# A change to a kernel

A Trainium2 kernel in Tile for eight cores. Each change is traced through the code before it is run; then its result is given, and at the end why.

## The inputs

From the reference program:

~~~python
D_MODEL = 1024
BATCH = 1
SEQ = 256
DEPTH = 1
D_MIX = D_MODEL
CONV_WIDTH = D_MIX // 2
CONV_GROUPS = 8
CONV_K = 3
GLA_WIDTH = D_MIX - CONV_WIDTH
GLA_HEADS = 4
GLA_DV = GLA_WIDTH // GLA_HEADS
GLA_DK = GLA_DV // 2
GLA_RANK = 16
GLA_NORMALIZER = 16.0
GLA_CHUNK = 64
N_EXPERTS = 32
TOP_K = 4
D_FF = D_MODEL
SWIGLU_LIMIT = 7.0
SWIGLU_ALPHA = 1.702
MOE_BLOCK = 256
RMS_EPS = 1e-5
D_IN = 3 * CONV_WIDTH + 2 * GLA_HEADS * GLA_DK + 2 * GLA_WIDTH + GLA_RANK
kernel_name = "hybrid_conv_gla_moe_block"
_drawn_inputs = setup_float32
def setup_float32(seed: int = 0) -> dict:
    key = jax.random.key(0)
    ks = jax.random.split(key, 17)
    f32 = jnp.float32
    def nrm(k, shape, scale):
        return jax.random.normal(k, shape, f32) * scale
    return {
        "x": nrm(ks[0], (BATCH, SEQ, D_MODEL), 1.0),
        "norm_mix_g": 1.0 + nrm(ks[1], (DEPTH, D_MODEL), 0.02),
        "w_in": nrm(ks[2], (DEPTH, D_MODEL, D_IN), D_MODEL ** -0.5),
        "conv_w": nrm(ks[3], (DEPTH, CONV_K, CONV_WIDTH), CONV_K ** -0.5),
        "w_gk_up": nrm(ks[4], (DEPTH, GLA_RANK, GLA_HEADS * GLA_DK), GLA_RANK ** -0.5),
        "b_gk_up": nrm(ks[5], (DEPTH, GLA_HEADS * GLA_DK), 0.1),
        "gla_norm_g": 1.0 + nrm(ks[6], (DEPTH, GLA_DV), 0.02),
        "w_out": nrm(ks[7], (DEPTH, D_MIX, D_MODEL), D_MIX ** -0.5),
        "norm_ffn_g": 1.0 + nrm(ks[8], (DEPTH, D_MODEL), 0.02),
        "w_router": nrm(ks[9], (DEPTH, D_MODEL, N_EXPERTS), D_MODEL ** -0.5),
        "b_router": nrm(ks[10], (DEPTH, N_EXPERTS), 0.01),
        "w_gate_up": nrm(ks[11], (DEPTH, N_EXPERTS, D_MODEL, 2 * D_FF), D_MODEL ** -0.5),
        "b_gate_up": nrm(ks[12], (DEPTH, N_EXPERTS, 2 * D_FF), 0.02),
        "w_down": nrm(ks[13], (DEPTH, N_EXPERTS, D_FF, D_MODEL), D_FF ** -0.5),
        "b_down": nrm(ks[14], (DEPTH, N_EXPERTS, D_MODEL), 0.02),
        "norm_final_g": 1.0 + nrm(ks[15], (D_MODEL,), 0.02),
    }
def setup_float32(seed=0):
    import zlib
    import numpy as np
    out = dict(_drawn_inputs(seed))
    spreads = {}
    factors = {'gla_norm_g': 3.248,
     'b_router': 2.917,
     'b_gate_up': 6.225,
     'b_down': 7.204,
     'norm_final_g': 2.868}
    for name, (base, spread) in spreads.items():
        noise = np.random.default_rng([zlib.crc32(name.encode()), seed]).standard_normal(out[name].shape)
        drawn = base * np.exp(spread * noise) if base else spread * noise
        out[name] = jnp.asarray(drawn.astype(out[name].dtype))
    for name, factor in factors.items():
        out[name] = (out[name] * factor).astype(out[name].dtype)
    return out
def setup_inputs():
    return {k: jnp.asarray(v).astype(jnp.bfloat16) for k, v in setup_float32(0).items()}
~~~

## The kernel

This version passes the check below.

~~~python
import math
from concourse import mybir
import concourse.bass as bass
FH = mybir.dt.float16
BF = mybir.dt.bfloat16
F32 = mybir.dt.float32
U32 = mybir.dt.uint32
ALU = mybir.AluOpType
ACT = mybir.ActivationFunctionType
AX = mybir.AxisListType
EPS = 1e-5
GROUPS = [list(range(8))]
C = 64
SIG7 = 1.0 / (1.0 + math.exp(-7.0 * 1.702))
def input_shard_spec():
    r8 = ("core_a", "core_b", "hbm")
    return {
        "conv_w": (None, None, ("core_a", "core_b")),
        "w_gk_up": (None, None, ("core_a", "core_b")),
        "b_gk_up": (None, ("core_a", "core_b")),
        "w_gate_up": (None, r8, None, None),
        "b_gate_up": (None, r8, None),
        "w_down": (None, r8, None, None),
        "b_down": (None, r8, None),
    }
def kernel(tc, ins, outs):
    nc = tc.nc
    V, S, PE, G = nc.vector, nc.scalar, nc.tensor, nc.gpsimd
    pid = nc.sync.partition_id()
    pid_a = nc.scalar.partition_id()
    pid_v = nc.vector.partition_id()
    pid_t = nc.tensor.partition_id()
    blk, odd = pid // 2, pid % 2
    blk_a, odd_a = pid_a // 2, pid_a % 2
    x_d = ins["x"][0]
    out_d = outs[0][0]
    def dep(a, b):
        tc.add_manual_dep(a.ins, b.ins.name, mybir.DependencyInfo(mybir.DependencyClass.Sync, mybir.DependencyReason.DATA), reason="pace")
    def order(a, b):
        tc.add_manual_dep(a.ins, b.ins.name, mybir.DependencyInfo(mybir.DependencyClass.NoSync, mybir.DependencyReason.DATA), reason="order")
    with tc.sbuf_pool(name="sb", bufs=1) as sb, tc.sbuf_pool(name="wgu", bufs=27) as wgup, \
         tc.sbuf_pool(name="wk", bufs=2) as wk, tc.psum_pool(name="ps", bufs=8) as psp:
        def T(name, shape, dt=F32, tag=None):
            return sb.tile(shape, dt, name=name, tag=tag or name)
        def ps(shape, dt=F32):
            return psp.tile(shape, dt, name="ps", tag="ps")
        S.preload_act_table_set("natural_log_exp_and_others")
        ones_b = T("ones_b", [128, 512], BF)
        V.memset(ones_b[:], 1.0)
        ones_f = T("ones_f", [128, 128])
        G.memset(ones_f[:], 1.0)
        ident_f = T("ident_f", [128, 128])
        G.affine_select(out=ident_f[:], in_=ones_f[:], pattern=[[-1, 128]], compare_op=ALU.is_equal, fill=0.0, base=0, channel_multiplier=1)
        identh = T("identh", [128, 128], FH)
        V.tensor_copy(identh[:], ident_f[:])
        ident = T("ident", [128, 128], BF)
        V.tensor_copy(ident[:], ident_f[:])
        ident8 = T("ident8", [128, 128], BF)
        V.tensor_scalar(ident8[:], ident_f[:], 0.125, None, ALU.mult)
        epst = T("epst", [128, 1])
        V.memset(epst[:], EPS)
        x_sb = T("x_sb", [128, 2, 1024], BF, "s0")
        vecA = T("vecA", [8, 128], BF)
        nc.sync.dma_start(out=x_sb[:, 0, :], in_=x_d[0:128, :])
        S.dma_start(out=x_sb[:, 1, :], in_=x_d[128:256, :])
        S.dma_start(out=vecA[:], in_=ins["norm_mix_g"][0].rearrange("(a p) -> a p", p=128))
        wi = T("wi", [128, 8, 400], BF, "s2")
        wv = ins["w_in"][0].rearrange("(a p) c -> p a c", p=128)
        def ldw(eng, dst, n, off):
            return eng.dma_start(out=wi[:, :, dst:dst + n], in_=wv[:, :, off if isinstance(off, slice) else bass.ds(off, n)])
        ldw(S, 384, 16, slice(3072, 3088))
        ldw(nc.sync, 64, 64, 128 * blk + 64 + odd * (1728 - 64 * blk))
        ldw(nc.sync, 128, 128, 512 + 128 * blk + 1536 * odd)
        ldw(S, 0, 64, 128 * blk_a + odd_a * (1536 - 64 * blk_a))
        ldw(nc.sync, 256, 128, 1024 + 128 * blk + 1536 * odd)
        wup_b = T("wup_b", [17, 64], BF)
        G.dma_start(out=wup_b[0:16, :], in_=ins["w_gk_up"][0])
        G.dma_start(out=wup_b[16:17, :], in_=ins["b_gk_up"][:, :])
        vecB = T("vecB", [32, 128], BF)
        G.memset(vecB[:], 0.0)
        G.dma_start(out=vecB[16:19, :], in_=ins["conv_w"][0])
        G.dma_start(out=vecB[19:20, :], in_=ins["gla_norm_g"][:, :])
        wo = T("wo", [128, 1024], BF)
        nc.sync.dma_start(out=wo[:], in_=ins["w_out"][0][bass.ds(128 * blk + 512 * odd, 128), :])
        wr_b = T("wr_b", [128, 8, 32], BF)
        nc.sync.dma_start(out=wr_b[:], in_=ins["w_router"][0].rearrange("(p a) c -> p a c", p=128))
        gff_b = T("gff_b", [128, 8], BF)
        nc.sync.dma_start(out=gff_b[:], in_=ins["norm_ffn_g"][0].rearrange("(p a) -> p a", p=128))
        brb = T("brb", [32, 32], BF)
        grow = T("grow", [2, 1024], BF)
        bgu = T("bgu", [4, 2048], BF)
        bd = T("bd", [4, 1024], BF)
        G.dma_start(out=brb[:], in_=ins["b_router"][:, :].to_broadcast([32, 32]))
        G.dma_start(out=grow[0:1, :], in_=ins["norm_ffn_g"][:, :])
        G.dma_start(out=grow[1:2, :], in_=ins["norm_final_g"][:].unsqueeze(0))
        G.dma_start(out=bgu[:], in_=ins["b_gate_up"][0])
        G.dma_start(out=bd[:], in_=ins["b_down"][0])
        wgu, wd = [], []
        stream = []
        def wload(out, in_, back=4):
            d = nc.sync.dma_start(out=out, in_=in_)
            if len(stream) >= back:
                dep(d, stream[-back])
            stream.append(d)
        for e in range(4):
            src = ins["w_gate_up"][0, e].rearrange("(a p) c -> p a c", p=128)
            wgu.append([])
            for dt in range(8):
                t = wgup.tile([128, 2048], BF, name="wt", tag="wt")
                for h in range(2):
                    wload(t[:, h * 1024:(h + 1) * 1024], src[:, dt, h * 1024:(h + 1) * 1024])
                wgu[e].append(t)
        for c in range(4):
            wd.append([wgup.tile([128, 8, 256], BF, name="wt", tag="wt") for _ in range(4)])
            for st in range(2):
                final = c == 3 and st == 1
                for lo, hi in ((0, 4), (4, 6), (6, 8)) if final else ((0, 4), (4, 8)):
                    for e in (2 * st, 2 * st + 1):
                        src = ins["w_down"][0, e].rearrange("(a p) c -> p a c", p=128)
                        wload(wd[c][e][:, lo:hi, :], src[:, lo:hi, c * 256:(c + 1) * 256], 4 if hi < 8 or not final else 6)
        mhalf = T("mhalf", [32, 1])
        V.memset(mhalf[:], -0.5)
        mc = T("mc", [128, 128])
        G.affine_select(out=mc[:], in_=ones_f[:], pattern=[[1, 128]], compare_op=ALU.is_ge, fill=0.0, base=0, channel_multiplier=-1)
        G.memset(mc[0:64, 64:128], 0.0)
        mc16 = T("mc16", [128, 128])
        G.tensor_scalar(mc16[:], mc[:], 1.0 / 16, None, ALU.mult)
        ms16 = T("ms16", [128, 128])
        G.affine_select(out=ms16[:], in_=ones_f[:], pattern=[[-1, 128]], compare_op=ALU.is_gt, fill=0.0, base=0, channel_multiplier=1)
        G.memset(ms16[64:128, 0:64], 0.0)
        G.tensor_scalar(ms16[:], ms16[:], 1.0 / 16, None, ALU.mult)
        lp = T("lp", [128, 128], BF)
        G.affine_select(out=lp[:], in_=ones_b[:, 0:128], pattern=[[1, 128]], compare_op=ALU.is_gt, fill=0.0, base=0, channel_multiplier=-1)
        io_s = T("io_s", [128, 256])
        G.iota(io_s[:], pattern=[[1, 256]], base=0, channel_multiplier=0, allow_small_or_imprecise_dtypes=True)
        ek_f = T("ek_f", [128, 16])
        V.tensor_reduce(ek_f[:], ident_f[:].rearrange("k (r m) -> k m r", r=8), axis=AX.X, op=ALU.add)
        ej = T("ej", [128, 2, 32], BF)
        G.memset(ej[:], 0.0)
        for j in range(2):
            V.tensor_copy(ej[:, j, 16 * j:16 * j + 16], ek_f[:])
        def warm(n, after=None):
            t = ps([128, 512])
            for _ in range(n):
                m = PE.matmul(t[:], ones_b[:, 0:128], ones_b[:], start=True, stop=True)
                if after is not None:
                    order(m, after)
                after = m
            return after
        wm = warm(20)
        ss = T("ss", [128, 2])
        junk = T("junk", [128, 1024], BF)
        junk2 = T("junk2", [128, 1024], BF, "s3")
        S.activation(junk[:], x_sb[:, 0, :], ACT.Square, accum_out=ss[:, 0:1])
        V.scalar_tensor_tensor(junk2[:], x_sb[:, 1, :], 1.0, x_sb[:, 1, :], ALU.mult, ALU.mult, accum_out=ss[:, 1:2])
        rstd = T("rstd", [128, 2])
        xn = T("xn", [128, 2, 1024], FH, "s1b")
        S.activation(rstd[:], ss[:], ACT.Ln, scale=1.0 / 1024, bias=epst[:])
        S.activation(rstd[:], rstd[:], ACT.Exp, scale=-0.5)
        for j in range(2):
            V.tensor_scalar(xn[:, j, :], x_sb[:, j, :], rstd[:, j:j + 1], None, ALU.mult)
        va_ps = ps([128, 8], BF)
        PE.transpose(va_ps[:], vecA[:], ident[0:8, 0:8])
        gmix = T("gmix", [128, 8])
        V.tensor_copy(gmix[:], va_ps[:])
        hT = T("hT", [128, 8, 256], FH, "s1")
        last = None
        for q in range(4):
            xt_ps = ps([128, 2, 256], FH)
            for k in range(2):
                dt = 2 * q + k
                for j in range(2):
                    last = PE.transpose(xt_ps[:, k, j * 128:(j + 1) * 128], xn[:, j, dt * 128:(dt + 1) * 128], identh[:])
                if k == 0:
                    V.tensor_scalar(hT[:, dt, :], xt_ps[:, k, :], gmix[:, dt:dt + 1], None, ALU.mult)
                else:
                    S.activation(hT[:, dt, :], xt_ps[:, k, :], ACT.Copy, scale=gmix[:, dt:dt + 1])
        vec_ps = ps([128, 32], BF)
        PE.transpose(vec_ps[:], vecB[:], ident[0:32, 0:32])
        vecT = T("vecT", [128, 32])
        V.tensor_copy(vecT[:], vec_ps[:])
        side = T("side", [128, 2, 4])
        G.memset(side[:, 0, :], 1.0)
        G.memset(side[:, 1, :], 0.0)
        G.memset(side[:, 0, 3:4], 0.0)
        G.memset(side[:, 1, 3:4], 1.0)
        vm = T("vm", [128, 4])
        V.tensor_tensor(vm[:].unsqueeze(1), vecT[:, 16:20].unsqueeze(1), side[:, bass.ds(pid_v % 2, 1), :], ALU.mult)
        mxw = T("mxw", [128, 12, 256], F32, "mx")
        mxn = iter(range(12))
        def M():
            return mxw[:, next(mxn), :]
        def proj(c0, m):
            p = ps([128, 256])
            for dt in range(8):
                PE.matmul(p[0:m, :], wi[:, dt, c0:c0 + m], hT[:, dt, :], start=dt == 0, stop=dt == 7)
            return p
        gk_ps = proj(384, 16)
        gkl = T("gkl", [32, 256])
        V.memset(gkl[:], 1.0)
        V.tensor_copy(gkl[0:16, :], gk_ps[0:16, :])
        wup = T("wup", [17, 64])
        V.tensor_copy(wup[:], wup_b[:])
        gg_ps = ps([128, 2, 64])
        for j in range(2):
            PE.matmul(gg_ps[:, j, :], gkl[0:17, j * 128:(j + 1) * 128], wup[:], start=True, stop=True)
        la_a = T("la_a", [128, 2, 64])
        S.activation(la_a[:], gg_ps[:], ACT.Abs)
        la_m = T("la_m", [128, 2, 64])
        V.tensor_scalar(la_m[:], gg_ps[:], 0.0, None, ALU.min)
        S.activation(la_a[:], la_a[:], ACT.Exp, scale=-1.0)
        S.activation(la_a[:], la_a[:], ACT.Ln, bias=1.0)
        la = T("la", [128, 2, 128])
        G.memset(la[:], 0.0)
        V.tensor_tensor(la[:, :, 0:64], la_m[:], la_a[:], ALU.subtract)
        kt = T("kt", [128, 2, 64])
        vt = T("vt", [128, 2, 128])
        for j in range(2):
            p = ps([128, 192])
            for dt in range(8):
                PE.matmul(p[:], hT[:, dt, j * 128:(j + 1) * 128], wi[:, dt, 64:256], start=dt == 0, stop=dt == 7)
            S.copy(kt[:, j, :], p[:, 0:64])
            V.tensor_copy(vt[:, j, :], p[:, 64:192])
        bT_ps = ps([128, 256])
        br_ps = ps([128, 2, 64])
        for j in range(2):
            PE.matmul(bT_ps[:, j * 128:(j + 1) * 128], la[:, j, :], mc16[:], start=True, stop=True)
            PE.matmul(br_ps[:, j, :], ms16[:], la[:, j, 0:64], start=True, stop=True)
        eb, enb, er = M(), M(), T("er", [128, 2, 64])
        S.activation(er[:], br_ps[:], ACT.Exp)
        S.activation(eb, bT_ps[:], ACT.Exp)
        S.activation(enb, bT_ps[:], ACT.Exp, scale=-1.0)
        kx = T("kx", [128, 2, 2, 128], F32, "hx")
        G.memset(kx[:], 0.0)
        for c in range(2):
            r = slice(64 * c, 64 * c + 64)
            G.tensor_tensor(kx[r, :, c, 0:64], kt[r], er[r], ALU.mult)
        p1 = proj(0, 128)
        pk = proj(64, 64)
        lo = slice(0, 64)
        qd, kd = T("qd", [128, 256], F32, "selg"), T("kd", [128, 256], F32, "sel")
        G.memset(qd[:], 0.0)
        G.memset(kd[:], 0.0)
        V.scalar_tensor_tensor(qd[lo, :], p1[lo, :], 0.125, eb[lo, :], ALU.mult, ALU.mult)
        V.tensor_tensor(kd[lo, :], pk[lo, :], enb[lo, :], ALU.mult)
        kv_ps = ps([128, 3, 128])
        for n in range(3):
            PE.matmul(kv_ps[:, n, :], kx[:, n // 2, n % 2, :], vt[:, n // 2, :], start=True, stop=True)
        sT = T("sT", [128, 2, 128], F32, "selT")
        sc_ps = ps([128, 2, 128])
        for j in range(2):
            cs = slice(j * 128, (j + 1) * 128)
            PE.matmul(sc_ps[:, j, :], kd[:, cs], qd[:, cs], start=True, stop=True)
            V.tensor_tensor(sT[:, j, :], sc_ps[:, j, :], mc[:], ALU.mult)
        p3 = proj(256, 128)
        p2 = proj(128, 128)
        st = []
        for n in range(3):
            f = T(f"st_f{n}", [128, 128])
            if n == 0:
                S.copy(f[:], kv_ps[:, n, :])
            else:
                V.scalar_tensor_tensor(f[:], st[-1][:], eb[:, 64 * n + 63:64 * n + 64], kv_ps[:, n, :], ALU.mult, ALU.add)
            st.append(f)
        gs, gd = M(), M()
        V.tensor_scalar(gd, p3[:], -1.0, 80.0, ALU.mult, ALU.min)
        S.activation(gd, gd, ACT.Exp)
        S.activation(gd, gd, ACT.Ln, bias=1.0)
        S.activation(gd, gd, ACT.Exp, scale=-1.0)
        V.scalar_tensor_tensor(gs, p3[:], vm[:, 3:4], gd, ALU.mult, ALU.mult)
        yC, yT = T("yC", [128, 256], FH), T("yT", [128, 256], FH)
        uc, cv, ug = T("uc", [128, 258]), M(), M()
        G.memset(uc[:, 0:2], 0.0)
        S.copy(ug, p1[:])
        V.tensor_tensor(uc[:, 2:258], ug, p3[:], ALU.mult)
        S.activation(cv, uc[:, 0:256], ACT.Copy, scale=vm[:, 0:1])
        V.scalar_tensor_tensor(cv, uc[:, 1:257], vm[:, 1:2], cv, ALU.mult, ALU.add)
        V.scalar_tensor_tensor(cv, uc[:, 2:258], vm[:, 2:3], cv, ALU.mult, ALU.add)
        V.tensor_tensor(yC[:], cv, p2[:], ALU.mult)
        o_ps = ps([128, 256])
        intra = []
        for j in range(2):
            intra.append(PE.matmul(o_ps[:, j * 128:(j + 1) * 128], vt[:, j, :], sT[:, j, :], start=j == 0, stop=False, skip_group_check=True))
        order(intra[1], intra[0])
        for n in range(1, 4):
            cs = slice(64 * n, 64 * n + 64)
            order(PE.matmul(o_ps[:, cs], st[n - 1][:], qd[:, cs], start=False, stop=True, skip_group_check=True), intra[n // 2])
        o2 = T("o2", [128, 256], BF)
        S.activation(o2[:], o_ps[:], ACT.Square)
        so_ps = ps([128, 256])
        PE.matmul(so_ps[:], ones_b[:, 0:128], o2[:], start=True, stop=True)
        ro = M()
        S.activation(ro, so_ps[:], ACT.Ln, scale=1.0 / 128, bias=epst[:])
        S.activation(ro, ro, ACT.Exp, scale=-0.5)
        V.tensor_tensor(gs, gs, o_ps[:], ALU.mult)
        V.tensor_tensor(yT[:], gs, ro, ALU.mult)
        bT = T("bT", [128, 4, 16])
        bgu_ps = ps([128, 16, 4], BF)
        for ft in range(16):
            PE.transpose(bgu_ps[:, ft, :], bgu[:, ft * 128:(ft + 1) * 128], ident[0:4, 0:4])
        S.copy(bT[:, :, 0:8].rearrange("p e f -> p f e"), bgu_ps[:, 0:8, :])
        S.activation(bT[:, :, 8:16].rearrange("p e f -> p f e"), bgu_ps[:, 8:16, :], ACT.Copy, bias=1.0)
        gffb, gfin = T("gffb", [32, 1024], BF), T("gfin", [32, 1024], BF)
        for r, g in enumerate((gffb, gfin)):
            for h in range(2):
                p = ps([32, 512])
                PE.matmul(p[:], ident[0:2, r:r + 1].to_broadcast([2, 32]), grow[:, h * 512:(h + 1) * 512], start=True, stop=True)
                S.copy(g[:, h * 512:(h + 1) * 512], p[:])
        px = T("px", [128, 2, 1024], FH, "s1")
        rx = T("rx", [128, 2, 1024], FH)
        hall = T("hall", [128, 2, 1056], BF)
        oall = T("oall", [128, 2, 1026], BF)
        ry = [T(f"ry{c}", [128, 2, 256], BF) for c in range(4)]
        for j in range(2):
            for h in range(2):
                p = ps([128, 512])
                cs = slice(h * 512, (h + 1) * 512)
                PE.matmul(p[:], ident8[:], x_sb[:, j, cs], start=True, stop=False)
                PE.matmul(p[:], yC[:, j * 128:(j + 1) * 128], wo[:, cs], start=False, stop=False)
                pxm = PE.matmul(p[:], yT[:, j * 128:(j + 1) * 128], wo[:, cs], start=False, stop=True)
                (V.tensor_copy if h else S.copy)(px[:, j, cs], p[:])
        cc_cm = tc.collective(replica_groups=GROUPS, shared_outs=[rx[:], hall[:], oall[:]] + [r[:] for r in ry], sems=10)
        with cc_cm as cc:
            def a2a(dst, src, sem, after=None):
                if after is not None:
                    dep(G.tensor_copy(src[:, 0, 0:1], src[:, 0, 0:1]), after)
                inc = cc.remote_dma_broadcast_einops(dst, src, remote_sem=sem, rearrange="R (S p) j f -> S (R p) j f")
                cc.wait_inc(sem, inc, acquire=[dst])
            def ag(dst, src, sem):
                inc = cc.remote_dma_broadcast_einops(dst, src, remote_sem=sem, repeat="R (j p) f -> S (R p) j f", sizes={"j": 2})
                cc.wait_inc(sem, inc, acquire=[dst])
            wm = warm(12, pxm)
            a2a(rx[:], px[:], cc.sems[0])
            x1 = T("x1", [32, 1024], F32, "s1b")
            ss2 = T("ss2", [32, 2])
            for h in range(2):
                p = ps([32, 512])
                cs = slice(h * 512, (h + 1) * 512)
                for j in range(2):
                    PE.matmul(p[:], ej[:, j, :], rx[:, j, cs], start=j == 0, stop=j == 1)
                S.activation(junk[0:32, cs], p[:], ACT.Square, accum_out=ss2[:, h:h + 1])
                V.tensor_copy(x1[:, cs], p[:])
            r2 = T("r2", [32, 1])
            V.tensor_tensor(r2[:], ss2[:, 0:1], ss2[:, 1:2], ALU.add)
            V.tensor_scalar(r2[:], r2[:], 1.0 / 1024, EPS, ALU.mult, ALU.add)
            G.tensor_tensor(r2[:], r2[:], mhalf[:], ALU.pow)
            hx = T("hx", [32, 1056], BF)
            wrg = T("wrg", [128, 8, 32])
            G.tensor_tensor(wrg[:], wr_b[:], gff_b[:].unsqueeze(2).to_broadcast([128, 8, 32]), ALU.mult)
            x1t_ps = ps([128, 8, 32])
            for dt in range(8):
                PE.transpose(x1t_ps[:, dt, :], x1[:].rearrange("t (p a) -> t a p", a=8)[:, dt, :], ident_f[0:32, 0:32])
            x1t = T("x1t", [128, 8, 32])
            S.copy(x1t[:], x1t_ps[:])
            V.scalar_tensor_tensor(hx[:, 0:1024], x1[:], r2[:], gffb[:], ALU.mult, ALU.mult)
            lg_ps = ps([32, 32])
            for dt in range(8):
                lgm = PE.matmul(lg_ps[:], x1t[:, dt, :], wrg[:, dt, :], start=dt == 0, stop=dt == 7)
            lg = T("lg", [32, 32])
            V.scalar_tensor_tensor(lg[:], lg_ps[:], r2[:], brb[:], ALU.mult, ALU.add)
            mx, mi = T("mx", [32, 8]), T("mi", [32, 8], U32)
            V.max(mx[:], lg[:])
            V.max_index(mi[:], mx[:], lg[:])
            mif = T("mif", [32, 4])
            V.tensor_copy(mif[:], mi[:, 0:4])
            nm = T("nm", [32, 1])
            V.tensor_scalar(nm[:], mx[:, 0:1], -1.0, None, ALU.mult)
            ex, es = T("ex", [32, 4]), T("es", [32, 1])
            S.activation(ex[:], mx[:, 0:4], ACT.Exp, bias=nm[:], accum_out=es[:])
            V.reciprocal(es[:], es[:])
            V.tensor_scalar(ex[:], ex[:], es[:], None, ALU.mult)
            eq = T("eq", [32, 4, 32])
            V.tensor_tensor(eq[:], io_s[0:32, 0:32].unsqueeze(1).to_broadcast([32, 4, 32]), mif[:].unsqueeze(2).to_broadcast([32, 4, 32]), ALU.is_equal)
            V.tensor_tensor(eq[:], eq[:], ex[:].unsqueeze(2).to_broadcast([32, 4, 32]), ALU.mult)
            gsum = T("gsum", [32, 32])
            V.tensor_reduce(gsum[:], eq[:].rearrange("p k e -> p e k"), axis=AX.X, op=ALU.add)
            V.tensor_copy(hx[:, 1024:1056], gsum[:])
            ag(hall[:], hx[:], cc.sems[1])
            warm(24, lgm)
            gf = T("gf", [128, 2, 4])
            V.tensor_copy(gf[:], hall[:, :, bass.ds(1024 + 4 * pid_v, 4)])
            mk = T("mk", [128, 2, 4], BF)
            V.tensor_scalar(mk[:], gf[:], 0.0, None, ALU.is_gt)
            pos_ps = ps([128, 2, 4])
            PE.matmul(pos_ps[:, 0, :], lp[:], mk[:, 0, :], start=True, stop=True)
            PE.matmul(pos_ps[:, 1, :], ones_b[:, 0:128], mk[:, 0, :], start=True, stop=False)
            PE.matmul(pos_ps[:, 1, :], lp[:], mk[:, 1, :], start=False, stop=True)
            po = T("po", [128, 2, 4])
            V.tensor_scalar(po[:], mk[:], -1000.0, 1000.0, ALU.mult, ALU.add)
            V.tensor_tensor(po[:], po[:], pos_ps[:], ALU.add)
            sel = T("sel", [128, 2, 4, C], BF)
            selg = T("selg", [128, 2, 4, C], BF)
            for j in range(2):
                V.tensor_tensor(sel[:, j], po[:, j].unsqueeze(2).to_broadcast([128, 4, C]), io_s[:, 0:C].unsqueeze(1).to_broadcast([128, 4, C]), ALU.is_equal)
            for j in range(2):
                G.tensor_tensor(selg[:, j], sel[:, j], gf[:, j].unsqueeze(2).to_broadcast([128, 4, C]), ALU.mult)
            xg = T("xg", [128, 4, 8, C], BF, "s0")
            selT = T("selT", [128, 2, 256], BF)
            p = ps([128, 2, 256], BF)
            for st in range(2):
                for j in range(2):
                    PE.transpose(p[:, st, j * 128:(j + 1) * 128], selg[:, j, 2 * st:2 * st + 2].rearrange("p e s -> p (e s)"), ident[:])
            V.tensor_copy(selT[:], p[:])
            cnt_ps = ps([128, 4])
            for j in range(2):
                PE.matmul(cnt_ps[:], ones_b[:, 0:128], mk[:, j, :], start=j == 0, stop=j == 1)
            cnt_f = T("cnt_f", [1, 1])
            V.tensor_reduce(cnt_f[:], cnt_ps[0:1, :], axis=AX.X, op=ALU.max)
            cnt_i = T("cnt_i", [1, 1], mybir.dt.int32)
            V.tensor_copy(cnt_i[:], cnt_f[:])
            most = nc.values_load(cnt_i[0:1, 0:1], engines=[PE.engine, V.engine, S.engine, G.engine, nc.sync.engine], min_val=0, max_val=256)
            mow = T("mow", [128, 2, 3, 8, C], F32, "mx")
            acts = T("acts", [128, 4, 8, C], BF, "s2")
            def gather(e):
                p = ps([128, 8, C])
                for dt in range(8):
                    for j in range(2):
                        PE.matmul(p[:, dt, :], hall[:, j, dt * 128:(dt + 1) * 128], sel[:, j, e, :], start=j == 0, stop=j == 1)
                (V.tensor_copy if e % 2 else S.copy)(xg[:, e], p[:])
            gT = T("gT", [4, 256], BF)
            gather(0)
            for e in range(4):
                gp, up = ps([128, 8, C]), ps([128, 8, C])
                for dt in range(8):
                    for ft in range(16):
                        o = (gp if ft < 8 else up)[:, ft % 8, :]
                        gum = PE.matmul(o, wgu[e][dt][:, ft * 128:(ft + 1) * 128], xg[:, e, dt, :], start=dt == 0 and ft % 8 == 0, stop=dt == 7, skip_group_check=True)
                        if ft % 8 == 0:
                            bank = gum
                        elif dt == 0:
                            order(gum, bank)
                    if dt == 3 and e < 3:
                        gather(e + 1)
                    if dt == 3 and e == 3:
                        gT_ps = ps([4, 256], BF)
                        for j in range(2):
                            PE.transpose(gT_ps[:, j * 128:(j + 1) * 128], hall[:, j, bass.ds(1024 + 4 * pid_t, 4)], ident[:])
                        V.tensor_copy(gT[:], gT_ps[:])
                gm, sg, um = (mow[:, e % 2, i] for i in range(3))
                V.tensor_tensor(gm, gp[:], bT[:, e, 0:8].unsqueeze(2).to_broadcast([128, 8, C]), ALU.add)
                S.activation(sg, gm, ACT.Sigmoid, scale=1.702)
                V.tensor_tensor(um, up[:], bT[:, e, 8:16].unsqueeze(2).to_broadcast([128, 8, C]), ALU.add)
                V.tensor_scalar(um, um, 8.0, -6.0, ALU.min, ALU.max)
                V.scalar_tensor_tensor(um, gm, 7.0, um, ALU.min, ALU.mult)
                V.scalar_tensor_tensor(acts[:, e], sg, SIG7, um, ALU.min, ALU.mult)
            yx = T("yx", [128, 2, 1024], BF)
            wm = gum
            for j in range(2):
                for h in range(2):
                    p = ps([128, 512])
                    m = PE.matmul(p[:], gT[:, j * 128:(j + 1) * 128], bd[:, h * 512:(h + 1) * 512], start=True, stop=True)
                    order(m, wm)
                    wm = m
                    S.copy(yx[:, j, h * 512:(h + 1) * 512], p[:])
            warm(10, wm)
            X = 256 - C
            sizes = [(o, min(128, X - o)) for o in range(0, X, 128)]
            fb = T("fb", [128, 12288], mybir.dt.uint8, "mx")
            used = [0]
            def F(shape, dt):
                n = 1
                for d in shape[1:]:
                    n *= d
                n *= 4 if dt == F32 else 2
                ap = fb[:, used[0]:used[0] + n].bitcast(dt)
                used[0] += n
                return ap if len(shape) == 2 else ap.rearrange("p (a b) -> p a b", a=shape[1])
            xg2, wst = F([128, 8, X], BF), F([128, 8, 256], BF)
            act2 = T("act2", [128, 8, X], BF, "s0")
            g2, s2, u2 = F([128, X], F32), F([128, X], F32), F([128, X], F32)
            sels = T("sels", [128, 2, 2, X], BF, "s1")
            sel2, selg2 = sels[:, 0], sels[:, 1]
            selT2, do2 = T("selT2", [128, 2, 256], BF, "s3"), F([128, 2, 256], BF)
            with tc.If(most > C):
                with tc.For_i(0, 4, 1) as e:
                    wg_d = ins["w_gate_up"][0].rearrange("e (a p) c -> p e a c", p=128)[:, bass.ds(e, 1)]
                    wd_d = ins["w_down"][0].rearrange("e (a p) c -> p e a c", p=128)[:, bass.ds(e, 1)]
                    for j in range(2):
                        V.tensor_scalar(sel2[:, j, :], io_s[:, C:256], po[:, j, bass.ds(e, 1)], None, ALU.is_equal)
                        V.tensor_scalar(selg2[:, j, :], sel2[:, j, :], gf[:, j, bass.ds(e, 1)], None, ALU.mult)
                    for dt in range(8):
                        p = ps([128, X])
                        for j in range(2):
                            PE.matmul(p[:], hall[:, j, dt * 128:(dt + 1) * 128], sel2[:, j, :], start=j == 0, stop=j == 1)
                        V.tensor_copy(xg2[:, dt, :], p[:])
                    for s, (o, n) in enumerate(sizes):
                        p = ps([128, 256], BF)
                        for j in range(2):
                            PE.transpose(p[0:n, j * 128:(j + 1) * 128], selg2[:, j, o:o + n], ident[:])
                        V.tensor_copy(selT2[0:n, s, :], p[0:n, :])
                    for ft in range(8):
                        gu = []
                        for h in range(2):
                            G.dma_start(out=wst[:, :, h * 128:(h + 1) * 128], in_=wg_d[:, 0, :, h * 1024 + ft * 128:h * 1024 + (ft + 1) * 128])
                        for h in range(2):
                            p = ps([128, X])
                            for dt in range(8):
                                PE.matmul(p[:], wst[:, dt, h * 128:(h + 1) * 128], xg2[:, dt, :], start=dt == 0, stop=dt == 7)
                            gu.append(p)
                        V.tensor_scalar(g2, gu[0][:], bT[:, bass.ds(e, 1), ft:ft + 1].rearrange('p a b -> p (a b)'), 7.0, ALU.add, ALU.min)
                        S.activation(s2, g2, ACT.Sigmoid, scale=1.702)
                        V.tensor_scalar(u2, gu[1][:], bT[:, bass.ds(e, 1), 8 + ft:9 + ft].rearrange('p a b -> p (a b)'), 8.0, ALU.add, ALU.min)
                        V.scalar_tensor_tensor(u2, u2, -6.0, g2, ALU.max, ALU.mult)
                        V.tensor_tensor(act2[:, ft, :], u2, s2, ALU.mult)
                    for c in range(4):
                        cs = slice(c * 256, (c + 1) * 256)
                        G.dma_start(out=wst, in_=wd_d[:, 0, :, cs])
                        for s, (o, n) in enumerate(sizes):
                            p = ps([128, 256])
                            for ft in range(8):
                                PE.matmul(p[0:n, :], act2[:, ft, o:o + n], wst[:, ft, :], start=ft == 0, stop=ft == 7)
                            V.tensor_copy(do2[0:n, s, :], p[0:n, :])
                        for j in range(2):
                            p = ps([128, 256])
                            for s, (o, n) in enumerate(sizes):
                                PE.matmul(p[:], selT2[0:n, s, j * 128:(j + 1) * 128], do2[0:n, s, :], start=s == 0, stop=s == len(sizes) - 1)
                            V.tensor_tensor(yx[:, j, cs], yx[:, j, cs], p[:], ALU.add)
            r3 = T("r3", [32, 1])
            res = T("res", [128, 2, 1024], BF, "s1")
            ss3 = T("ss3", [32, 4])
            fin_ps = []
            xh = [T("xh0", [32, 1024], BF, "wo"), T("xh1", [32, 1024], BF, "gffb")]
            G.tensor_copy(xh[0][:], x1[:])
            G.tensor_tensor(xh[1][:], x1[:], xh[0][:], ALU.subtract)
            def residual():
                p, c = ps([32, 256]), len(fin_ps)
                m = [PE.matmul(p[:], ident[0:32, 0:32], xh[h][:, c * 256:(c + 1) * 256], start=h == 0, stop=False) for h in range(2)]
                order(m[1], m[0])
                fin_ps.append((p[:], m[1]))
            def finish(c):
                cs, (p, m) = slice(c * 256, (c + 1) * 256), fin_ps[c]
                for j in range(2):
                    r = PE.matmul(p, ej[:, j, :], ry[c][:, j, :], start=False, stop=j == 1)
                    order(r, comb)
                    order(r, m)
                    m = r
                S.activation(junk[0:32, cs], p, ACT.Square, accum_out=ss3[:, c:c + 1])
                of = T(f"of{c}", [32, 258], BF)
                V.tensor_tensor(of[:, 0:256], p, gfin[:, cs], ALU.mult)
                w = 256
                if c == 2:
                    V.tensor_reduce(r3[:], ss3[:, 0:3], axis=AX.X, op=ALU.add)
                    V.tensor_scalar(r3[:], r3[:], 1.0 / 1024, EPS, ALU.mult, ALU.add)
                if c == 3:
                    order(S.activation(ss3[:, 3:4], ss3[:, 3:4], ACT.Ln, scale=1.0 / 1024, bias=r3[:]), pre)
                    S.activation(of[:, 256:258].bitcast(F32), ss3[:, 3:4], ACT.Exp, scale=-0.5)
                    w = 258
                ag(oall[:, :, c * 256:c * 256 + w].bitcast(F32), of[:, 0:w].bitcast(F32), cc.sems[6 + c])
            for c in range(4):
                cs = slice(c * 256, (c + 1) * 256)
                do = wk.tile([128, 2, 256], BF, name="do")
                for st in range(2):
                    p = ps([128, 256])
                    for ft in range(8):
                        for h in range(2):
                            e = 2 * st + h
                            PE.matmul(p[64 * h:64 * h + 64, :], acts[:, e, ft, :], wd[c][e][:, ft, :], start=ft == 0, stop=ft == 7, skip_group_check=True)
                    ev = (V.tensor_copy if st else S.copy)(do[:, st, :], p[:])
                    if c == 0 and st == 0:
                        pre = S.preload_act_table_set("natural_log_exp_and_others")
                        order(pre, ev)
                py = T(f"py{c}", [128, 2, 256], BF, ("la", "gkl", "vt", "x1t")[c])
                for j in range(2):
                    p = ps([128, 256])
                    if c == 3:
                        PE.matmul(p[:], ident[:], yx[:, j, cs], start=True, stop=False)
                    for st in range(2):
                        comb = PE.matmul(p[:], selT[:, st, j * 128:(j + 1) * 128], do[:, st, :], start=c < 3 and st == 0, stop=st == 1)
                    if c < 3:
                        V.tensor_tensor(py[:, j, :], p[:], yx[:, j, cs], ALU.add)
                    else:
                        (V.tensor_copy if j else S.copy)(py[:, j, :], p[:])
                residual()
                a2a(ry[c][:], py[:], cc.sems[2 + c], stream[-2] if c < 2 else None)
            for c in range(4):
                finish(c)
        for j in range(2):
            for h in range(2):
                cs = slice(512 * h, 512 * h + 512)
                V.tensor_scalar(res[:, j, cs], oall[:, j, cs], oall[:, j, 1024:1026].bitcast(F32), None, ALU.mult)
                (S if h else nc.sync).dma_start(out=out_d[j * 128:(j + 1) * 128, cs], in_=res[:, j, cs])
~~~

## The check

Each version is built for the chip and then run in the instruction-level simulator with its race detector on. The run must end, and the outputs must be finite and agree with the reference within bounds. A version can fail by a data race, a semaphore race, a deadlock, NaN or inf, wrong values, a read of memory that it has not written, or a refusal by the build. The simulator fills memory that was never written with NaN and refuses most reads of bytes that still belong to an earlier tile. Tile gives a tile its slot at its first write; tiles of one tag take their slots in the order in which the code first writes them, while other ready work may be reordered; a deadlock over slots is found when the kernel is built.

## Change 1, to the kernel above

~~~diff
--- before.py
+++ after.py
@@ -114,10 +114,10 @@
             wd.append([wgup.tile([128, 8, 256], BF, name="wt", tag="wt") for _ in range(4)])
             for st in range(2):
                 final = c == 3 and st == 1
-                for lo, hi in ((0, 4), (4, 6), (6, 8)) if final else ((0, 4), (4, 8)):
+                for lo, hi in ((0, 2), (2, 5), (5, 6), (6, 7), (7, 8)) if final else ((0, 4), (4, 8)):
                     for e in (2 * st, 2 * st + 1):
                         src = ins["w_down"][0, e].rearrange("(a p) c -> p a c", p=128)
-                        wload(wd[c][e][:, lo:hi, :], src[:, lo:hi, c * 256:(c + 1) * 256], 4 if hi < 8 or not final else 6)
+                        wload(wd[c][e][:, lo:hi, :], src[:, lo:hi, c * 256:(c + 1) * 256], 8 if final and lo >= 5 else 4)
         mhalf = T("mhalf", [32, 1])
         V.memset(mhalf[:], -0.5)
         mc = T("mc", [128, 128])
@@ -522,6 +522,10 @@
             xh = [T("xh0", [32, 1024], BF, "wo"), T("xh1", [32, 1024], BF, "gffb")]
             G.tensor_copy(xh[0][:], x1[:])
             G.tensor_tensor(xh[1][:], x1[:], xh[0][:], ALU.subtract)
+            actc = T("actc", [128, 3, 128], BF, "s3")
+            G.tensor_copy(actc[:].rearrange("p k (e s) -> p k e s", e=2), acts[:, 2:4, 5:8, :].rearrange("p e k s -> p k e s"))
+            actT = T("actT", [128, 3, 128], BF, "s0")
+            actk = T("actk", [128, 3, 2, 256], BF, "mx")
             def residual():
                 p, c = ps([32, 256]), len(fin_ps)
                 m = [PE.matmul(p[:], ident[0:32, 0:32], xh[h][:, c * 256:(c + 1) * 256], start=h == 0, stop=False) for h in range(2)]
@@ -549,33 +553,54 @@
             for c in range(4):
                 cs = slice(c * 256, (c + 1) * 256)
                 do = wk.tile([128, 2, 256], BF, name="do")
+                if c == 3:
+                    residual()
                 for st in range(2):
+                    if c == 3 and st == 1:
+                        for k in range(3):
+                            p = ps([128, 2, 256])
+                            for h in range(2):
+                                PE.matmul(p[:, h, :], actT[64 * h:64 * h + 64, k, :], selT[64 * h:64 * h + 64, 1, :], start=True, stop=True)
+                            (V.tensor_copy if k == 1 else S.copy)(actk[:, k], p[:])
                     p = ps([128, 256])
-                    for ft in range(8):
+                    last = 8 if c < 3 or st == 0 else 5
+                    for ft in range(last):
                         for h in range(2):
                             e = 2 * st + h
-                            PE.matmul(p[64 * h:64 * h + 64, :], acts[:, e, ft, :], wd[c][e][:, ft, :], start=ft == 0, stop=ft == 7, skip_group_check=True)
+                            PE.matmul(p[64 * h:64 * h + 64, :], acts[:, e, ft, :], wd[c][e][:, ft, :], start=ft == 0, stop=ft == last - 1, skip_group_check=True)
                     ev = (V.tensor_copy if st else S.copy)(do[:, st, :], p[:])
                     if c == 0 and st == 0:
                         pre = S.preload_act_table_set("natural_log_exp_and_others")
                         order(pre, ev)
+                if c == 2:
+                    actT_ps = ps([128, 3, 128], BF)
+                    for k in range(3):
+                        PE.transpose(actT_ps[:, k, :], actc[:, k, :], ident[:])
+                    V.tensor_copy(actT[:], actT_ps[:])
                 py = T(f"py{c}", [128, 2, 256], BF, ("la", "gkl", "vt", "x1t")[c])
+                pj = [ps([128, 256]) for _ in range(2)]
                 for j in range(2):
-                    p = ps([128, 256])
                     if c == 3:
-                        PE.matmul(p[:], ident[:], yx[:, j, cs], start=True, stop=False)
+                        PE.matmul(pj[j][:], ident[:], yx[:, j, cs], start=True, stop=False)
                     for st in range(2):
-                        comb = PE.matmul(p[:], selT[:, st, j * 128:(j + 1) * 128], do[:, st, :], start=c < 3 and st == 0, stop=st == 1)
+                        comb = PE.matmul(pj[j][:], selT[:, st, j * 128:(j + 1) * 128], do[:, st, :], start=c < 3 and st == 0, stop=c < 3 and st == 1)
+                if c == 3:
+                    for k in range(3):
+                        for h in range(2):
+                            for j in range(2):
+                                m = PE.matmul(pj[j][:], actk[:, k, h, j * 128:(j + 1) * 128], wd[3][2 + h][:, 5 + k, :], start=False, stop=k == 2 and h == 1)
+                                order(m, comb)
+                                comb = m
+                for j in range(2):
                     if c < 3:
-                        V.tensor_tensor(py[:, j, :], p[:], yx[:, j, cs], ALU.add)
+                        V.tensor_tensor(py[:, j, :], pj[j][:], yx[:, j, cs], ALU.add)
                     else:
-                        (V.tensor_copy if j else S.copy)(py[:, j, :], p[:])
-                residual()
-                a2a(ry[c][:], py[:], cc.sems[2 + c], stream[-2] if c < 2 else None)
+                        (V.tensor_copy if j else S.copy)(py[:, j, :], pj[j][:])
+                if c < 3:
+                    residual()
+                a2a(ry[c][:], py[:], cc.sems[2 + c], stream[-5] if c < 2 else None)
             for c in range(4):
                 finish(c)
-        for j in range(2):
-            for h in range(2):
-                cs = slice(512 * h, 512 * h + 512)
-                V.tensor_scalar(res[:, j, cs], oall[:, j, cs], oall[:, j, 1024:1026].bitcast(F32), None, ALU.mult)
-                (S if h else nc.sync).dma_start(out=out_d[j * 128:(j + 1) * 128, cs], in_=res[:, j, cs])
+        for i, (j, lo, hi) in enumerate(((0, 0, 256), (0, 256, 768), (0, 768, 1024), (1, 0, 512), (1, 512, 1024))):
+            V.tensor_scalar(res[:, j, lo:hi], oall[:, j, lo:hi], oall[:, j, 1024:1026].bitcast(F32), None, ALU.mult)
+            (S if i % 2 else nc.sync).dma_start(out=out_d[j * 128:(j + 1) * 128, lo:hi], in_=res[:, j, lo:hi])
~~~

### Trace

1. The diff, hunk by hunk.
 - Final `wload` pieces: `wd[3][2]` and `wd[3][3]` arrive as (0,2), (2,5), (5,6), (6,7), (7,8), with lookback 8 for `lo >= 5`. Pool `wgup`, sync queue.
 - New `actc` (tag `s3`, GpSimd copy), `actT` (tag `s0`) and `actk` (tag `mx`).
 - c == 3: `residual()` moves to the front. Three K=64 matmul pairs fill `actk`. The st == 1 loop stops at `last = 5`.
 - c == 2: three transposes into `actT_ps`, copied to `actT`.
 - `pj`: two PSUM tiles are live together. For c == 3 six more matmuls accumulate in each.
 - `a2a` pacing moves from `stream[-2]` to `stream[-5]`.
 - The output loop becomes five pieces.

2. Load pieces. The ranges 0-2, 2-5, 5-6, 6-7 and 7-8 cover all eight `a` rows once, for e = 2 and e = 3. The last ten stream entries are -10/-9 for (0,2), -8/-7 for (2,5), -6/-5 for (5,6), -4/-3 for (6,7) and -2/-1 for (7,8).
 The lookback only paces: `dep(d, stream[-back])` points to an earlier DMA, so no cycle comes from it. The destinations are disjoint.
 First-write order of the 48 `wt` tiles is unchanged. Tile 47 needs the slot of tile 20, which is `wgu[2][4]` and is released by PE work of expert 2. This closes.

3. `stream[-5]` in `a2a`. For c = 0 and 1 the GpSimd copy waits for the (5,6) load of `wd[3][3]`. Could that load wait on GpSimd work queued behind the copy? It waits for earlier stream entries and for `wgu` slots, which PE releases before the c loop. No exchange result is needed, so there is no cycle.

4. `actc`. `acts[:, 2:4, 5:8, :]` is [128, 2, 3, 64], rearranged to [128, 3, 2, 64]. The output view `p k (e s)` with e=2 gives the same shape. Both are bf16 in SBUF, legal for GpSimd.
 Every `acts[:, e]` is written by VectorE at the end of the expert loop, before this line. Tag `s3` goes junk2, selT2, actc. selT2 is written and read only inside the If, which precedes. 768 bytes fit in the 2048-byte slot.

5. `actT` and `actk` tags. `s0` goes x_sb, xg, act2, actT. xg is last read by the gate-up matmuls and act2 inside the If, and 768 bytes fit in 4096. `mx` goes mxw, mow, fb, actk, and 3072 bytes fit in 12288. No slot grows.
 At c == 2, `PE.transpose(actT_ps[:, k, :], actc[:, k, :], ident[:])` gives partitions (e s) and columns f. The BF output has even unit-step runs, and each k starts 256 bytes apart. `V.tensor_copy(actT[:], actT_ps[:])` follows and precedes every c == 3 read.

6. Algebra of the replacement. For ft = 5, 6, 7 the old path was acts.T @ wd followed by selT. The new one forms actk[f, t] = sum over s of actT[s, f] * selT[s, t], then actk.T @ `wd[3][2 + h][:, 5 + k, :]`.
 Partitions 64h to 64h+63 of `selT[:, 1, :]` are expert 2 + h, because st = 1 holds experts 2 and 3. The h index matches on both sides. Values agree apart from bf16 rounding.

7. The `actk` matmuls on PSUM. The lines are
 `p = ps([128, 2, 256])`
 `PE.matmul(p[:, h, :], actT[64 * h:64 * h + 64, k, :], selT[64 * h:64 * h + 64, 1, :], start=True, stop=True)`.
 `p` is fp32: 2 × 256 × 4 = 2048 bytes, exactly one bank. For k = 0, h = 0 contracts over partitions 0-63, hence the upper row groups of the array, and writes columns 0-255 on all 128 partitions. h = 1 contracts over partitions 64-127, hence the other row groups, and writes columns 256-511 of the same bank on the same four quadrants.
 Question: are these two writes kept apart in time? Nothing in the code lies between them: no `order`, no evacuation, no other matmul. Their operands are ready together, since both come from the same `actT` and `selT`.

8. What orders them. The Trainium skill, in "TensorE: Matmul & The Clock Gate", says LDWEIGHTS to another row group is pulled ahead and that matmuls on distinct row tiles run concurrently, starting about 4 ns apart. They complete in program order, but their write streams overlap: 256 columns each, more than 100 ns at full clock.
 The skill, in "PSUM — Partial Sum Buffer", says different row tiles cannot access the same PSUM bank at the same time and that software must synchronise them. At four or more fp32 columns per matmul in one bank and quadrant, the measured result is the collision error. Here there are 256 columns.
 Does Tile insert a wait? Its bank tracking gives two TensorE instructions queue order only, and different row tiles that write one bank are the named exception, where the advice is to give each row tile its own PSUM tile. One `p` is shared here. Even an `order` edge would add queue order only. The hazard stands.

9. Could disjoint columns save it? The rule goes by bank and quadrant, not address. Both outputs cover partitions 0-127 of one bank, so all four quadrants are shared. The same pair repeats for k = 1 and k = 2, three pairs in all.

10. Other split matmuls. `p[64 * h:64 * h + 64, :]` over `acts[:, e, ft, :]` contracts over all 128 partitions and lands on different output partitions. These are column tiles writing disjoint quadrants, which the skill allows in one bank. In `gather`, `pj` and the `actk.T @ wd` products, K is 128, so no row tiling arises. The collision is confined to the new `actk` pairs.

11. Accumulation in `pj`. For c == 3, `ident`/`yx` starts each bank, then two selT matmuls with `stop=False`, then k = 0..2, h = 0..1, j = 0..1, with stop at k == 2 and h == 1. The chain `order(m, comb)` keeps these after the selT products. pj[0] and pj[1] are different banks, so interleaving them clears no bits of the other. For c < 3, start at st 0 and stop at st 1 stay complete.

12. PSUM slots. By c == 3, four `fin_ps` tiles are held for `finish`, leaving four. The sequence is st 0 `p`, three `actk` tiles, st 1 `p`, `pj[0]`, `pj[1]`. Each of the first five is evacuated by VectorE or ScalarE with no need of a later tile, and `pj` needs two together. This fits. `residual()` at the front of c == 3 needs only `xh`, already written.

13. Output. Row half 0 is cut at 256 and 768, row half 1 at 512, covering 0-1024 in both. Each DMA reads the `res` range just written, and `oall[:, j, 1024:1026]` is the last gathered scale. This closes.

14. Weighing. The new buffers, the algebra, the slots and the pacing close. The fault is in the three pairs of K=64 matmuls on row halves 0 and 64 that write one bank on all quadrants with nothing between them. It arises on every schedule that leaves them adjacent, as the code writes them. The first failure expected is a PSUM bank conflict between TensorE writes, at the first `actk` pair. The remaining doubt is whether the detector models two row tiles as overlapping.

Verdict before the run: it fails with a data race (chance of passing: 13 in 100).

### Result

The version failed with a data race.

~~~text
concourse.bass_interp.WorkerRaceCondition: Worker process crashed during simulation: 1 (exit code 1), 2 (exit code 1), 3 (exit code 1), 4 (exit code 1), 5 (exit code 1), 6 (exit code 1), 7 (exit code 1), 8 (exit code 1)
Worker 1 raised bass_rust.PsumBankConflict: PSUM bank conflict (core 0): PE WRITE(ps_1993) and the earlier PE WRITE(ps_1993) both use PSUM bank 4, partitions 0-31, and nothing orders them: the earlier instruction is PE instruction #1840 and engine PE is only synchronized with PE instructions through #1790. PSUM collision: two Tensor Engine matmuls from different row tiles (stationary operands at SBUF partitions 0 and 64, tiling mode 64x128) write the same PSUM bank quadrant (partitions 0-127 and 0-127) without ordering. The PE array runs different row tiles of one tiling mode concurrently; on  [cut]
Prior Instruction I-1994 :  PE Matmult out=[dt.float32@ps_1993_set:[[512, 128], [1, 256]]] in=[dt.bfloat16@selT_747_set+256:[[512, 64], [1, 256]], dt.bfloat16@actT_1808_set:[[384, 64], [1, 128]]] start_tensor_calc=True stop_tensor_calc=True tile_size=(64, 128) tile_position=(0, 0) ldweights=False  layer=timed_kernel
Current Instruction I-1995 :  PE Matmult out=[dt.float32@ps_1993_set+256:[[512, 128], [1, 256]]] in=[dt.bfloat16@selT_747_set+33024:[[512, 64], [1, 256]], dt.bfloat16@actT_1808_set+24576:[[384, 64], [1, 128]]] start_tensor_calc=True stop_tensor_calc=True tile_size=(64, 128) tile_position=(64, 0) ldweights=False  update:S[PE_88]+=2 layer=timed_kernel
Prior Instruction Traceback:
File "kernel.py", line 563, in kernel
PE.matmul(p[:, h, :], actT[64 * h:64 * h + 64, k, :], selT[64 * h:64 * h + 64, 1, :], start=True, stop=True)
~~~

## Trying a fix

Steps 7 to 9 found it: `ps_1993` is the shared fp32 `p`, I-1994 the h = 0 product at tile position (0, 0), I-1995 h = 1 at (64, 0), offset 256. Here each row tile gets its own PSUM tile; an `order` edge supplies no completion wait.

~~~diff
--- before.py
+++ after.py
@@ -559,8 +559,8 @@
                     if c == 3 and st == 1:
                         for k in range(3):
-                            p = ps([128, 2, 256])
                             for h in range(2):
-                                PE.matmul(p[:, h, :], actT[64 * h:64 * h + 64, k, :], selT[64 * h:64 * h + 64, 1, :], start=True, stop=True)
-                            (V.tensor_copy if k == 1 else S.copy)(actk[:, k], p[:])
+                                p = ps([128, 256])
+                                PE.matmul(p[:], actT[64 * h:64 * h + 64, k, :], selT[64 * h:64 * h + 64, 1, :], start=True, stop=True)
+                                (V.tensor_copy if h else S.copy)(actk[:, k, h], p[:])
                     p = ps([128, 256])
                     last = 8 if c < 3 or st == 0 else 5
~~~

Each product now has its own bank, and a slot returns to TensorE only after its evacuation, so two row tiles never write one bank unordered. Six tiles replace three, beside four held `fin_ps` tiles; four slots remain, and each new tile is freed by its own copy, so no slot cycle arises. `actk` keeps its layout and rounding. The deeper load lookback or the late exchanges could still hide a fault, which leaves moderate doubt. Chance of passing: 86 in 100.

The patched version passed the check.

The run confirms that giving each row tile its own `p` removes the conflict and that the six tiles fit in the slots. It does not test the deeper lookback or the late exchanges alone, and the patched version was not run on a chip. The patch cures the fault and keeps the change. It gives up one evacuation per `k` for both halves: six copies replace three.

## Why change 1 failed

The rule comes from the PSUM page of the Trainium skill: matmuls of different row tiles may not write one PSUM bank at the same time, and software must keep them apart.

Before the change no such pair existed: the w_down products for `ft` 5 to 7 contracted over all 128 partitions, and their two halves were column tiles on disjoint quadrants.

A run on the chip would go wrong too: the skill reports measured error 1004 for such pairs at four or more fp32 columns.

The trace in hindsight. The forecast of the trace was right. Steps 7 to 9 decided it and hold. The message settles step 14's doubt whether the detector models row tiles as overlapping.

Step 11 is too wide in "The chain `order(m, comb)` keeps these after the selT products". At the first `m`, `comb` is only the last of four such products, j = 1 and st = 1, which writes `pj[1]`. The products into `pj[0]` get no edge from that chain; their order rests on Tile's own tracking. The patched version keeps those lines and passed.

Step 3 is too wide in "No exchange result is needed". The `wgu` slots are freed by expert matmuls that read `xg`, which is gathered from `hall`, the result of the `ag` exchange. That exchange is issued before the GpSimd copy, so the conclusion that there is no cycle stands.

To carry over. When a change splits a contraction over partition halves, check that matmuls whose operands start at different SBUF partitions do not write one PSUM bank and quadrant without a wait for completion between them, even at disjoint columns. Queue order on the Tensor Engine does not keep row tiles apart.
